# A change to a kernel

A Trainium2 kernel in Tile. Each change is traced through the code before it is run; then its result is given, and at the end why.

## The inputs

From the reference program:

~~~python
D_MODEL = 1024
BATCH = 1
SEQ = 256
DEPTH = 2
N_A = DEPTH // 2
N_B = DEPTH - N_A
CONV_WIDTH = 31
N_HEADS = 8
HEAD_DIM = 64
V_DIM = 2 * HEAD_DIM
QK_WIDTH = 2 * N_HEADS * HEAD_DIM
V_WIDTH = N_HEADS * V_DIM
N_BUCKETS = 32
MAX_DISTANCE = 128
Q_BLOCK = 128
N_EXPERTS = 16
N_GROUPS = 4
EXPERTS_PER_GROUP = N_EXPERTS // N_GROUPS
TOP_K = 2
D_EXPERT = 512
ALPHA = (2.0 * DEPTH) ** 0.25
BETA = (8.0 * DEPTH) ** -0.25
LN_EPS = 1e-5
DEPTH_2 = 1
N_META = 16
SSD_HEAD_DIM = 64
SSD_INNER = D_MODEL
SSD_HEADS = SSD_INNER // SSD_HEAD_DIM
SSD_GROUPS = 2
SSD_STATE = 128
SSD_CONV = 4
CHUNK = 128
SB_HEAD_DIM = 64
SB_WIDTH = D_MODEL
SB_HEADS = SB_WIDTH // SB_HEAD_DIM
MIX_WIDTH = SSD_INNER + SB_WIDTH
D_FF = 256 * ((8 * D_MODEL // 3 + 255) // 256)
FFN_CONV = 3
EPS = 1e-6
XBC_WIDTH = SSD_INNER + 2 * SSD_GROUPS * SSD_STATE
OFF_Z = 0
OFF_XBC = OFF_Z + SSD_INNER
OFF_DT = OFF_XBC + XBC_WIDTH
OFF_Q = OFF_DT + SSD_HEADS
OFF_K = OFF_Q + SB_WIDTH
OFF_V = OFF_K + SB_WIDTH
def setup_inputs(seed=0):
    out = dict(first_inputs(seed))
    for name, value in second_inputs(seed + 1).items():
        if name != "x":
            out[name + "_2"] = value
    return out
def setup_inputs(seed=0):
    import zlib
    import numpy as np
    out = dict(_drawn_inputs(seed))
    spreads = {}
    factors = {'b_subln_g': 2.852, 'ssd_conv_b_2': 6.832, 'ffn_conv_b_2': 8.0}
    for name, (base, spread) in spreads.items():
        noise = np.random.default_rng([zlib.crc32(name.encode()), seed]).standard_normal(out[name].shape)
        drawn = base * np.exp(spread * noise) if base else spread * noise
        out[name] = __import__('jax').numpy.asarray(drawn.astype(out[name].dtype))
    for name, factor in factors.items():
        out[name] = (out[name] * factor).astype(out[name].dtype)
    return out
~~~

## The kernel

This version passes the check below. Parts that the changes do not touch are left out, as marked.

~~~python
import math
from contextlib import ExitStack
import ml_dtypes
import numpy as np
import concourse.bass as bass
import concourse.tile as tile
from concourse import mybir
F32 = mybir.dt.float32
FR = mybir.dt.float32r
BF16 = mybir.dt.bfloat16
I32 = mybir.dt.int32
AF = mybir.ActivationFunctionType
ALU = mybir.AluOpType
AX = mybir.AxisListType
P = 128
D = 1024
KT = D // P
T = 256
TB = T // P
DEPTH = 2
CW = 31
NH = 8
N_BUCKETS = 32
MAX_DISTANCE = 128
NE = 16
NG = 4
EG = 4
DE = 512
CAP = 64
ALPHA = (2.0 * DEPTH) ** 0.25
LN_EPS = 1e-5
LAMBDA_INIT = 0.8 - 0.6 * math.exp(-0.3 * 1)
NMETA = 16
L = NMETA + T
SH = 16
EPS = 1e-6
DFF = 2816
FT = DFF // P
XT = 12
NEG = -1e30
# ... lines 41 to 53 stand in the diff
COLS = {
    "a": [("b_pw1", 16), ("w_dw", KT * CW), ("b_dw", KT), ("a_g", KT), ("a_b", KT)],
    "m": [("subln_g", 1), ("mix_g0", KT), ("mix_b0", KT), ("ffn_g0", KT), ("ffn_b0", KT), ("mix_g1", KT), ("mix_b1", KT),
          ("router_w", KT * NE)],
    "e": [("fin_g", KT), ("fin_b", KT), ("mix_pre", KT), ("cw", XT * 4), ("cb", XT), ("ssd_g", KT), ("sb_g", KT), ("mix_post", KT),
          ("ffn_pre", KT), ("fw", FT * 3), ("fb", FT), ("ssd_d", KT), ("w_dt", KT * 16)],
}
COL_AT = {}
for _g, _c in COLS.items():
    _n = 0
    for _name, _w in _c:
        COL_AT[_name] = (_g, _n)
        _n += _w
ROWS = [("b_pw2", D), ("mix_g0", D), ("mix_b0", D), ("ffn_g0", D), ("ffn_b0", D), ("mix_g1", D), ("mix_b1", D),
        ("ffn_post", D), ("router_b", NE), ("dt_bias", 16), ("a_log", 16), ("lam", 256)]
ROW_AT = {}
_n = 0
for _name, _w in ROWS:
    ROW_AT[_name] = (_n, _w)
    _n += _w
NROW = _n
def shape_constants():
    i = np.arange(P)
    tie = np.where(np.arange(4)[None, :] < np.arange(4)[:, None], 0.0, np.finfo(np.float32).tiny)
    last = np.ones((P, 3))
    last[:112, 2] = 0.0
    return {
        "m": {"ident": np.eye(P), "iota": np.broadcast_to(1 + np.arange(CAP), (P, CAP)), "tie": np.broadcast_to(tie.reshape(1, 16), (P, 16))},
        "mb": {"before": i[:, None] < i[None, :], "ones_b": np.ones((P, P))},
        "e": {"tri": i[:, None] <= i[None, :], "mean": np.full((P, P), 1.0 / D), "ntri": -(i[:, None] >= i[None, :]).astype(np.float32),
              "ones": np.ones((P, P)), "nones": -np.ones((P, P)), "last": last},
        "eb": {"ident_b": np.eye(P), "mgt": np.where(i[:, None] > i[None, :], NEG, 0.0), "mge": np.where(i[:, None] >= i[None, :], NEG, 0.0),
               "mge_last": np.where((i[:, None] >= i[None, 112:]) | (i[:, None] < 112), NEG, 0.0)},
    }
def bucket_onehot():
    m = np.arange(384)
    rel = 255 - m
    n = np.maximum(rel, 0)
    nf = np.maximum(n, 1).astype(np.float32)
    me = N_BUCKETS // 2
    large = me + (np.log(nf / np.float32(me)) / np.float32(math.log(MAX_DISTANCE / me)) * np.float32(N_BUCKETS - me)).astype(np.int32)
    large = np.minimum(large, N_BUCKETS - 1)
    b = np.where(n < me, n, large)
    oh = (b[None, :] == np.arange(N_BUCKETS)[:, None]) & (rel >= 0)[None, :]
    neg = np.where(rel >= 0, 0.0, NEG)[None, :]
    out = np.zeros((N_BUCKETS + 1, 384), np.float32)
    out[:N_BUCKETS] = oh
    out[N_BUCKETS:] = neg
    return out
CST, CST_AT = {}, {}
for _g, _c in shape_constants().items():
    _n = 0
    for _name, _v in _c.items():
        CST_AT[_name] = (_g, _n, _v.shape[1])
        _n += _v.shape[1]
    CST[_g] = np.concatenate([np.asarray(_v, np.float32) for _v in _c.values()], 1).astype(ml_dtypes.bfloat16 if _g.endswith("b") else np.float32)
def feat(v):
    v = np.asarray(v)
    return v.reshape(-1, P).T
def pack(I):
    g = {k: np.asarray(v) for k, v in I.items()}
    a = {}
    x = g["x"][0]
    a["x"] = x
    a["xT"] = x.T.reshape(KT, P, T).transpose(1, 0, 2)
    c = {}
    c["b_pw1"] = feat(g["a_b_pw1"][0])
    c["w_dw"] = g["a_w_dw"][0].T.reshape(KT, P, CW).transpose(1, 0, 2).reshape(P, -1)
    c["b_dw"] = feat(g["a_b_dw"][0])
    c["a_g"] = feat(g["a_ln_g"][0])
    c["a_b"] = feat(g["a_ln_b"][0])
    c["subln_g"] = g["b_subln_g"][0].reshape(P, 1)
    c["fin_g"] = feat(g["ln_ffn_g"][1])
    c["fin_b"] = feat(g["ln_ffn_b"][1])
    c["mix_pre"] = feat(g["mix_pre_g_2"][0])
    c["cw"] = g["ssd_conv_w_2"][0].T.reshape(XT, P, 4).transpose(1, 0, 2).reshape(P, -1)
    c["cb"] = feat(g["ssd_conv_b_2"][0])
    c["ssd_g"] = feat(g["ssd_norm_g_2"][0])
    c["sb_g"] = feat(g["sb_norm_g_2"][0])
# ... lines 133 to 142 left out
    c["router_w"] = g["router_w"].reshape(KT, P, NE).transpose(1, 0, 2).reshape(P, -1)
# ... lines 144 to 171 left out
    for l in range(DEPTH):
        us = []
        for p in range(NE // 2):
# ... lines 175 to 195 left out
class Net:
    LAG = LAGS[0]
    def __init__(self, tc, I, out, dbg=None):
        self.tc = tc
        self.nc = tc.nc
        self.I = I
# ... lines 202 to 205 left out
        self.live = []
# ... lines 207 to 211 left out
        self.held = {}
# ... lines 213 to 218 left out
        self.held[name] = pool.tile(list(src.shape), BF16 if name[-1] == "b" else F32, name=name)
        dma(self.held[name], src)
    def col(self, name, j=0, n=1):
        g, at = COL_AT[name]
        return self.held[f"cols_{g}"][:, at + j:at + j + n]
    def cst(self, name):
        g, at, n = CST_AT[name]
        return self.held[f"cst_{g}"][:, at:at + n]
    def row(self, name, pool, tag, late=False):
        at, n = ROW_AT[name]
# ... lines 229 to 235 left out
        return self.ps.tile([P, 512], F32, tag="ps", name=name)
    def pool(self, ctx, name, bufs, side="right", **k):
        return ctx.enter_context(self.tc.tile_pool(name=name, bufs=bufs, side=side, reuse_waits="tile", **k))
# ... lines 239 to 270 left out
    def open_ring(self, ctx, ring, n):
        self.flush()
# ... lines 273 to 276 left out
    def flush(self, lag=0):
        while len(self.used) > lag:
            r = self.used.pop(0)
            if r in self.rings and self.issued < len(self.plan) and self.retire.get(r, self.plan[self.issued][0]) == self.plan[self.issued][0]:
                self.issue(r)
    def half(self, nm, i, s):
        if not self.live:
            self.flush()
# ... lines 285 to 287 left out
        self.flush(self.LAG)
# ... lines 289 to 291 left out
    def after(self, ins, prev):
        self.tc.add_manual_dep(ins.ins, prev.ins.name, mybir.DependencyInfo(mybir.DependencyClass.NoSync, mybir.DependencyReason.DATA), reason="order")
        return ins
    def preload(self, table):
        a = self.nc.scalar
        i = a.preload_act_table_set(table) if isinstance(table, str) else a.preload_act_table(table)
        self.tc.keep_in_program_order(i)
    def warm(self, n):
        pw = self.bank("warm")
        for _ in range(n):
            m = self.nc.tensor.matmul(pw, self.warm_b, self.warm_b[:, 0:1].to_broadcast([P, 512]), start=True, stop=True)
# ... lines 303 to 317 left out
        mm(ps, lh, rh, start=first, stop=False)
        mm(ps, lh, rl, start=False, stop=False)
        mm(ps, ll, rh, start=False, stop=last)
    def rsqrt(self, v, shape, name):
# ... lines 322 to 324 left out
        yi = y.bitcast(I32)
        nc.vector.tensor_scalar(yi, v.bitcast(I32), 1, None, op0=ALU.arith_shift_right)
# ... lines 327 to 332 left out
    def rsqrt_wide(self, pm, y, n, name):
# ... lines 334 to 336 left out
        if name == "mix":
            nc.scalar.activation(y, pm, AF.Ln, bias=self.eps)
        nc.vector.tensor_scalar(v, pm, EPS, None, op0=ALU.add)
        if name != "mix":
# ... lines 341 to 355 left out
    def normalize(self, src, dst, name, table=None):
# ... lines 357 to 366 left out
        if table:
            self.preload(table)
# ... lines 369 to 388 left out
    def build(self, phases="ABCDE"):
        tc, nc = self.tc, self.nc
        self.order(phases)
        with ExitStack() as ctx:
# ... lines 393 to 399 left out
            self.preload(AF.Sigmoid)
            self.warm(W["start"])
# ... lines 402 to 422 left out
            self.flush()
            c3.close()
            self.warm(W["f0"])
            self.normalize(src, xs, "f0")
# ... lines 427 to 434 left out
            self.flush()
# ... lines 436 to 440 left out
            if "E" in phases:
                self.warm(W["f1"])
                self.normalize(src, xs, "f1")
# ... lines 444 to 446 left out
    def inject(self, name):
        xs = [self.act.tile([P, D], F32, tag=f"xacc{tb}", name=f"inj_{name}{tb}") for tb in range(TB)]
# ... lines 449 to 466 left out
    def rel_bias(self, pool):
# ... lines 468 to 477 left out
        nc.scalar.dma_start(self.vecd, vec.unsqueeze(1).to_broadcast([NH, P, 384]))
# ... lines 479 to 486 left out
    def phase_a(self, late, early, c3):
# ... lines 488 to 513 left out
        def diags():
            n = 0
            for i in range(NPE):
                for k in range(0, CW, TAPS):
                    t = e4.tile([P, 2, TAPS, P], FR, tag="dg", name=f"dg{i}_{k}")
                    at, m = i * CW + k, min(TAPS, CW - k)
                    for s, w in enumerate((wch.bitcast(F32), wcl)):
# ... lines 521 to 525 left out
                        else:
                            nc.gpsimd.tensor_tensor(t[:, s, :m], self.ident.unsqueeze(1).to_broadcast([P, m, P]),
                                                    w[:, at:at + m].unsqueeze(2).to_broadcast([P, m, P]), ALU.mult)
# ... lines 529 to 540 left out
        res = [self.act.tile([P, D], F32, tag=f"xacc{tb}", name=f"res{tb}") for tb in range(TB)]
# ... lines 542 to 574 left out
        self.preload("natural_log_exp_and_others")
# ... lines 576 to 581 left out
                nc.tensor.transpose(halves[tb][j // 4][:, j % 4 * P:(j % 4 + 1) * P], y[:, j, tb * P:(tb + 1) * P], self.ident)
        self.warm(W["a"])
        self.normalize(halves, n, "a", AF.Silu)
        early.close()
        self.open_ring(c3, "ring3", RING3[0])
        self.open_ring(c3, "ring5", RING3[1])
        sh = a.tile([P, KT, T], FR, tag="ah", name="sh")
        sl = a.tile([P, KT, T], FR, tag="al", name="sl")
        def evac(j, pt):
            s = a2.tile([P, T], F32, tag="sil", name=f"sil{j}")
            nc.scalar.activation(s, pt, AF.Silu, bias=self.col("a_b", j), scale=self.col("a_g", j))
            nc.vector.tensor_copy(sh[:, j], s)
            nc.vector.tensor_tensor(sl[:, j], s, sh[:, j].bitcast(F32), ALU.subtract)
        self.to_fm(n, evac, "s")
        for tb in range(TB):
            self.tc.keep_in_program_order(nc.vector.scalar_tensor_tensor(res[tb], res[tb], ALPHA, bp2, op0=ALU.mult, op1=ALU.add))
        self.preload("natural_log_exp_and_others")
        self.proj_q("pw2", range(4), sh, sl, lo=nc.gpsimd, done= lambda tb, nh, pp: nc.vector.tensor_tensor(
            res[tb][:, nh * 512:(nh + 1) * 512], pp, res[tb][:, nh * 512:(nh + 1) * 512], ALU.add))
        self.rows[0] = self.mix_rows(0)
        self.warm(W["l0"])
        self.norm_rows(res, "l0", AF.Sigmoid)
        late.close()
        self.open_ring(c3, "ring4", RING4)
        return res
    def proj_q(self, nm, units, ah, al, done, pp=None, lo=None):
        pp = pp or [[self.bank(f"{nm}_{tb}{nh}") for nh in range(2)] for tb in range(TB)]
        k0 = 0
        for u in units:
            w = self.unit(nm, u)
            hl = {}
            steps = [(kk, tb, nh) for kk in range(2) for tb in range(TB) for nh in range(2)]
            if u == KT // 2 - 1:
                steps.sort(key=lambda x: x[1:])
            for kk, tb, nh in steps:
                if kk not in hl:
                    hl[kk] = self.split_half(w, kk, lo=lo if not k0 else None)
                    k0 += 1
                wh, wl = hl[kk]
                k = 2 * u + kk
                s = slice(nh * 512, nh * 512 + 512)
                t = slice(tb * P, tb * P + P)
                self.mm3(pp[tb][nh], ah[:, k, t], al[:, k, t], wh[:, s], wl[:, s], k == 0, k == KT - 1)
                if k == KT - 1:
                    done(tb, nh, pp[tb][nh])
        return pp
    def mix_rows(self, l, late=True):
        return [self.row(f"mix_{c}{l}", self.yy, t, late) for c, t in (("g", "yh"), ("b", "yl"))]
    def moe(self, l, n, gname, bname, last_rings, rows):
        nc = self.nc
        with ExitStack() as ctx:
            b1 = self.pool(ctx, f"mb1_{l}", 1)
            b2 = self.pool(ctx, f"mb2_{l}", 2)
            self.LAG = LAGS[1]
            self.retire = {r: f"moe{l}" for r in last_rings}
            xacc = n
            x1 = [self.act.tile([P, D], F32, tag=f"x{tb}", name=f"x1_{l}{tb}") for tb in range(TB)]
            g_row, b_row = rows
            half = b1.tile([P, KT // 2, T], F32, tag="xe", name=f"x1T{l}")
            x1T = [half[:, 0:2], half[:, 2:4]] + [b1.tile([P, 2, T], F32, tag=t, name=f"x1T{l}{t}") for t in ("S", "sT")]
            def evac(j, pt):
                d = x1T[j // 2][:, j % 2]
                if j // 2 % 2 == 0:
                    nc.vector.tensor_scalar(d, pt, self.col(gname, j), self.col(bname, j), op0=ALU.mult, op1=ALU.add)
                else:
                    nc.scalar.activation(d, pt, AF.Identity, bias=self.col(bname, j), scale=self.col(gname, j))
            self.to_fm(n, evac, f"x1T{l}")
            lg = self.bank(f"lg{l}")
            affT = b1.tile([NE, T], F32, tag="h", name=f"affT{l}")
            rw = self.col("router_w", 0, KT * NE).rearrange("p (k e) -> p k e", k=KT)
            for k in range(KT):
                nc.tensor.matmul(lg[:NE, :T], rw[:, k], x1T[k // 2][:, k % 2], start=k == 0, stop=k == KT - 1)
            nc.scalar.activation(affT, lg[:NE, :T], AF.Sigmoid)
            pa = self.bank(f"aff{l}")
            for tb in range(TB):
                nc.tensor.transpose(pa[:, tb * NE:(tb + 1) * NE], affT[:, tb * P:(tb + 1) * P], self.ident[:NE, :NE])
            aff = pa[:, :TB * NE].rearrange("p (t e) -> p t e", t=TB)
            self.warm(W["lg"])
            for tb, eng in enumerate((nc.vector, nc.gpsimd)):
# ... lines 661 to 668 stand in the diff
                st = sts[:, p % 2]
                for tb in range(TB):
                    nc.vector.tensor_tensor(st[:, tb], self.cst("iota").unsqueeze(1).to_broadcast([P, 2, CAP]),
                                            posm[:, tb, 2 * p:2 * p + 2].unsqueeze(2).to_broadcast([P, 2, CAP]), ALU.is_equal)
                return st
            def gather(p, st):
                xe = b1.tile([P, KT, P], F32, tag="xe", name=f"xe{l}{p}")
                for h in range(2):
                    px = self.bank(f"px{l}{p}{h}").rearrange("p (k s) -> p k s", k=4)
                    for k in range(4):
                        c = slice((4 * h + k) * P, (4 * h + k + 1) * P)
                        for tb in range(TB):
                            nc.tensor.matmul(px[:, k], x1[tb][:, c], st[:, tb].rearrange("p e s -> p (e s)"), start=tb == 0, stop=tb == TB - 1)
                    if h:
                        nc.scalar.activation(xe[:, 4 * h:4 * h + 4], px, AF.Copy)
                    else:
                        nc.vector.tensor_copy(xe[:, 4 * h:4 * h + 4], px)
                return xe
            def slots(p, st):
                pt = self.bank(f"pst{l}{p}")
                sT = sTs[:, p % 2]
                gc = b2.tile([P, 1], F32, tag="gc", name=f"gc{l}{p}")
                for tb in range(TB):
                    nc.tensor.transpose(pt[:, tb * P:(tb + 1) * P], st[:, tb].rearrange("p e s -> p (e s)"), self.ident)
                for e in range(2):
                    for tb in range(TB):
                        nc.tensor.matmul(pt[64 * e:64 * e + 64, TB * P:TB * P + 1], st[:, tb, e], gates[:, tb, 2 * p + e:2 * p + e + 1], start=tb == 0, stop=tb == TB - 1)
                nc.vector.tensor_copy(sT, pt[:, :TB * P].rearrange("p (t s) -> p t s", t=TB))
                nc.vector.tensor_copy(gc, pt[:, TB * P:TB * P + 1])
                return sT, gc
            def col2(ps, a, b, ra, rb, first, last):
                nc.tensor.matmul(ps[0:64], a, ra, start=first, stop=last)
                self.upped = nc.tensor.matmul(ps[64:128], b, rb, start=first, stop=last)
            def two_halves(i, s, k):
                return [self.half(f"moe{l}", i + e, s).rearrange("p (k n) -> p k n", k=k) for e in range(2)]
            def up(p, q, xe, name):
                ps = self.bank(f"{name}{l}{p}")
                for h in range(2):
                    for s in range(2):
                        wa, wb = two_halves(12 * p + 4 * q + 2 * h, s, 2)
                        for kk in range(2):
                            k = 4 * h + 2 * s + kk
                            col2(ps, xe[:, k, 0:64], xe[:, k, 64:128], wa[:, kk], wb[:, kk], k == 0, k == KT - 1)
                return ps
            def combine(yh, yl, sT, p, last=None, tbs=range(TB)):
                pin = (lambda ins: self.after(ins, self.upped)) if last and p < 7 else lambda ins: None
                for tb in tbs:
                    for nh in range(2):
                        pc = last[tb][nh] if last else self.bank(f"pc{l}{p}{tb}{nh}")
                        s = slice(nh * 512, nh * 512 + 512)
                        pin(nc.tensor.matmul(pc, sT[:, tb], yh[:, s], start=not last, stop=False))
                        pin(nc.tensor.matmul(pc, sT[:, tb], yl[:, s], start=False, stop=not last or p == 7))
# ... lines 721 to 728 stand in the diff
            def split(tb, high, low, eng):
                xh, xl = [self.act.tile([P, D], FR, tag=t, name=f"x{c}_{l}{tb}") for c, t in (("h", high), ("l", low))]
                nc.scalar.activation(xh, xacc[tb], AF.Copy)
                eng.tensor_tensor(xl, xacc[tb], xh.bitcast(F32), ALU.subtract)
                return xh, xl
            def residual(tb, xh, xl):
                for nh in range(2):
                    s = slice(nh * 512, (nh + 1) * 512)
                    nc.tensor.matmul(sums[tb][nh], identr, xh[:, s], start=True, stop=False)
                    nc.tensor.matmul(sums[tb][nh], identr, xl[:, s], start=False, stop=False)
            for p in range(8):
                if p == 7:
                    parts = split(0, "x0", "x1", nc.gpsimd)
                pg = up(p, 0, xe, "pg")
                if p == 7:
                    sums = [[self.bank(f"sum{l}{tb}{nh}") for nh in range(2)] for tb in range(TB)]
                    residual(0, *parts)
                    parts = split(1, "xacc0", "x0", nc.vector)
                pu = up(p, 1, xe, "pu")
                if p == 7:
                    residual(1, *parts)
                h = b1.tile([P, DE], F32, tag="h", name=f"h{l}{p}")
                nc.scalar.activation(h, pg, AF.Silu)
                if p == 7:
                    self.preload("natural_log_exp_and_others")
                nc.vector.tensor_tensor(h, h, pu, ALU.mult)
# ... lines 755 to 766 stand in the diff
                    combine(*prev, sums, [0])
                pt = self.bank(f"pht{l}{p}").rearrange("p (k s) -> p k s", k=4)
                for k in range(4):
                    nc.tensor.transpose(pt[:, k], h[:, k * P:(k + 1) * P], self.ident)
                hT = b1.tile([P, 4, P], F32, tag="h", name=f"hT{l}{p}")
                nc.scalar.activation(hT[:, 0:2], pt[:, 0:2], AF.Copy)
                nc.vector.tensor_copy(hT[:, 2:4], pt[:, 2:4])
                if prev:
                    combine(*prev, sums, [1] if sums else range(TB))
                py = [self.bank(f"py{l}{p}{nh}") for nh in range(2)]
                for hh in range(2):
                    for kk in range(2):
                        wa, wb = two_halves(12 * p + 8 + 2 * hh, kk, 1)
                        k = 2 * hh + kk
                        for nh in range(2):
                            s = slice(nh * 512, nh * 512 + 512)
                            col2(py[nh], hT[:, k, 0:64], hT[:, k, 64:128], wa[:, 0, s], wb[:, 0, s], k == 0, k == 3)
                yh = self.yy.tile([P, D], FR, tag="yh", name=f"yh{l}{p}")
                yl = self.yy.tile([P, D], FR, tag="yl", name=f"yl{l}{p}")
                for nh in range(2):
                    s = slice(nh * 512, nh * 512 + 512)
                    nc.scalar.activation(yh[:, s], py[nh], AF.Copy, scale=gc)
                    nc.vector.scalar_tensor_tensor(yl[:, s], py[nh], gc, yh[:, s].bitcast(F32), op0=ALU.mult, op1=ALU.subtract)
                prev = (yh, yl, sT, p)
            combine(*prev, sums)
            if f"y{2 * l + 1}0" in self.dbg:
                for tb in range(TB):
                    t = self.act.tile([P, D], F32, tag=f"xacc{tb}", name=f"d_{l}{tb}")
                    for nh in range(2):
                        nc.vector.tensor_copy(t[:, nh * 512:(nh + 1) * 512], sums[tb][nh])
                    self.dump(f"y{2 * l + 1}{tb}", t)
        self.LAG = LAGS[0]
        return [self.act.tile([P, D], F32, tag=f"xacc{tb}", name=f"y_{l}{tb}") for tb in range(TB)], sums
    def rank(self, pool, v, n, name):
        nc = self.nc
        g = v.shape[1]
        vi = v.unsqueeze(2).to_broadcast([P, g, n, n])
        vj = v.unsqueeze(3).to_broadcast([P, g, n, n])
        tie = self.cst("tie").rearrange("p (j i) -> p j i", j=4)[:, :n, :n].unsqueeze(1).to_broadcast([P, g, n, n])
        d = pool.tile([P, g, n, n], F32, tag="h", name=f"rkd_{name}")
        nc.vector.tensor_tensor(d, vi, vj, ALU.subtract)
        nc.vector.tensor_tensor(d, d, tie, ALU.is_ge)
        rk = pool.tile([P, g, n], F32, tag=f"rk{g}", name=f"rk_{name}")
        nc.vector.tensor_reduce(rk, d, AX.X, ALU.add)
        return rk
    def route(self, l, b1, aff):
        nc = self.nc
        t1 = lambda name, shape, dt=F32, tag=None: b1.tile(shape, dt, tag=tag or name, name=f"{name}{l}")
        sel = t1("sel", [P, TB * NG, EG])
        nc.vector.tensor_tensor(sel.rearrange("p (t g) e -> p t (g e)", t=TB), aff, self.rbias.unsqueeze(1).to_broadcast([P, TB, NE]), ALU.add)
        rk = self.rank(b1, sel, EG, f"e{l}")
        top = t1("top", [P, TB * NG, EG])
        nc.vector.scalar_tensor_tensor(sel, rk, 1.5, sel, op0=ALU.is_lt, op1=ALU.mult)
        gs = t1("gs", [P, TB, NG])
        nc.vector.tensor_reduce(gs.rearrange("p t g -> p (t g)"), sel, AX.X, ALU.add)
        nc.vector.tensor_scalar(top, rk, 1.5, None, op0=ALU.is_lt)
        rg = self.rank(b1, gs, NG, f"g{l}")
        mask = t1("mask", [P, TB, NE], tag="sel")
        maskb = t1("maskb", [P, TB, NE], BF16)
        for m in (maskb, mask):
            nc.vector.scalar_tensor_tensor(m.rearrange("p t (g e) -> p (t g) e", g=NG), rg.rearrange("p t g -> p (t g)").unsqueeze(2).to_broadcast([P, TB * NG, EG]),
                                           0.5, top, op0=ALU.is_lt, op1=ALU.mult)
        pp = self.bank(f"pos{l}")
        nc.tensor.matmul(pp[:, 0:16], self.cst("before"), maskb[:, 0], start=True, stop=True)
        nc.tensor.matmul(pp[:, 16:32], self.cst("ones_b"), maskb[:, 0], start=True, stop=False)
# ... lines 832 to 856 stand in the diff
            w = self.yy.tile([P, D], F32, tag="yl", name="ovw")[:, :512]
            nc.sync.dma_start(w, units[bass.ds(p * 12 + i, 1), :, kk * 512:(kk + 1) * 512].rearrange("o p n -> p (o n)"))
# ... lines 859 to 864 stand in the diff
                    pt = self.bank("ovt").rearrange("p (k s) -> p k s", k=4)
                    for k in range(4):
                        nc.tensor.transpose(pt[:, k], x1[tb][:, (4 * h + k) * P:(4 * h + k + 1) * P], self.ident)
                    nc.vector.tensor_copy(xT[:, 4 * h:4 * h + 4], pt)
                with tc.For_i(0, NE // 2) as p:
                    for s in range(2):
                        pq = []
                        for q in range(2):
                            ps = self.bank(f"ov{q}")
                            for k in range(KT):
                                nc.tensor.matmul(ps, xT[:, k], chunk(p, 4 * q + 2 * (k // 4) + s, k % 4), start=k == 0, stop=k == KT - 1)
                            pq.append(ps)
                        hh = self.yy.tile([P, 2, DE], F32, tag="yh", name="ovh")
                        h, hT = hh[:, 0], hh[:, 1].rearrange("p (k s) -> p k s", k=4)
                        nc.scalar.activation(h, pq[0], AF.Silu)
                        nc.vector.tensor_tensor(h, h, pq[1], ALU.mult)
                        pt = self.bank("ovt").rearrange("p (k s) -> p k s", k=4)
                        for k in range(4):
                            nc.tensor.transpose(pt[:, k], h[:, k * P:(k + 1) * P], self.ident)
                        nc.vector.tensor_copy(hT, pt)
                        for nh in range(2):
                            ps = self.bank("ovy")
                            for k in range(4):
# ... lines 888 to 894 stand in the diff
        nc = self.nc
        late, early = ExitStack(), ExitStack()
        a = self.pool(late, "pcl", 1)
        self.wsp = self.pool(late, "wspc", 3)
        e1 = self.pool(early, "pce", 1)
        if self.vecd is None:
            self.rel_bias(e1)
        e2 = self.pool(early, "pce2", 2)
        e4 = self.pool(early, "pce4", 4)
        g_row = self.row("ffn_g0", self.yy, "yh")
        b_row = self.row("ffn_b0", self.yy, "yl")
        top = ExitStack()
        ex = self.pool(top, "pcx", 1)
        xh = ex.tile([P, KT, T], FR, name="cxh")
        xl = ex.tile([P, KT, T], FR, name="cxl")
        def evac(j, pt):
            t = e4.tile([P, 384], F32, tag="e", name=f"xt{j}")[:, :T]
            self.moved = nc.scalar.activation(t, pt, AF.Identity, bias=self.col("ffn_b0", j), scale=self.col("ffn_g0", j))
            nc.vector.tensor_copy(xh[:, j], t)
            (nc.gpsimd if j in (1, 3, 5) else nc.vector).tensor_tensor(xl[:, j], t, xh[:, j].bitcast(F32), ALU.subtract)
        w0 = self.unit("wk", 0)
        ahead = [self.split_half(w0, 0, nc.gpsimd, self.rooted), self.split_half(w0, 1, nc.vector, self.scaled)]
        self.to_fm(n, evac, "x2T")
        first = [(nc.vector, self.moved)]
        lp = self.row("lam", e1, "lam").rearrange("p (a b d) -> p a b d", a=2, b=2)
        lpp = e1.tile([P, 2, 64], F32, name="lpp")
        le = self.tiny.tile([P, 2], F32, tag="le", name="le")
        nlam = e1.tile([P, 1], F32, name="nlam")
        gl = e1.tile([P, 1], F32, name="gl")
        xacc = n
        def dense(nm, u, done):
            w = None if ahead else self.unit(nm, u)
            if nm == "wk":
                pb = self.bank(f"{nm}{u}").rearrange("p (s t) -> p s t", s=2)
            for s in range(2):
                if nm == "wq":
                    pb = {s: self.bank(f"{nm}{u}{s}")[:, :T]}
                wh, wl = [t.rearrange("p (k m) -> p k m", k=KT) for t in (ahead.pop(0) if ahead else self.split_half(w, s, *first.pop() if first else ()))]
                for k in range(KT):
                    self.mm3(pb[:, s] if nm == "wk" else pb[s], wh[:, k], wl[:, k], xh[:, k], xl[:, k], k == 0, k == KT - 1)
                if nm == "wq":
                    done(s, pb[s])
            if nm == "wk":
                done(slice(0, 2), pb)
        V = [e1.tile([P, D], F32, name=f"V{tb}") for tb in range(TB)]
        def values(nh):
            pp = [self.bank(f"wv{nh}{tb}") for tb in range(TB)]
            for u in range(2):
                w = self.unit("wv", 2 * nh + u)
                for s in range(2):
                    wh, wl = [t.rearrange("p (k m) -> p k m", k=2) for t in self.split_half(w, s)]
                    for kk in range(2):
                        k = 4 * u + 2 * s + kk
                        for tb in range(TB):
                            t = slice(tb * P, tb * P + P)
                            self.mm3(pp[tb], xh[:, k, t], xl[:, k, t], wh[:, kk], wl[:, kk], k == 0, k == KT - 1)
            for tb in range(TB):
                nc.scalar.activation(V[tb][:, nh * 512:(nh + 1) * 512], pp[tb], AF.Copy)
        def project(u):
            kq = []
            for nm in ("wk", "wq"):
                t = e2.tile([P, 2, T], F32, tag=nm, name=f"{nm}T{u}")
                dense(nm, u, lambda s, pb: nc.scalar.activation(t[:, s], pb, AF.Copy))
                kq.append(t)
            return kq
        def bias(u):
            bt = e2.tile([P, 2, 256], F32, tag="bt", name=f"bt{u}")
            nc.scalar.dma_start(bt, bass.AP(tensor=self.vecd.tensor, offset=self.vecd.offset + 2 * u * P * 384 + P - 1, ap=[[383, P], [P * 384, 2], [1, 256]]))
            return bt
        def scores(u, kt, qt):
            bt = bias(u)
            pbs = {}
            for b in range(2):
                for hh in range(2):
                    pbs[hh, b] = self.bank(f"sc{u}{hh}{b}")
                for q in range(2):
                    for hh in range(2):
                        r = slice(64 * hh, 64 * hh + 64)
                        pb = pbs[hh, b]
# ... lines 974 to 980 left out
            for b in range(2):
                for hh in range(2):
# ... lines 983 to 987 left out
                    nc.vector.tensor_reduce(m[:, 0:1], e[:, :256], AX.X, ALU.max, negate=True)
                    nc.vector.tensor_reduce(m[:, 1:2], e[:, 256:], AX.X, ALU.max, negate=True)
# ... lines 990 to 1012 left out
        def attend(u, pTs):
# ... lines 1014 to 1027 left out
            nc.vector.tensor_tensor(o.rearrange("p q h d -> p (q h) d"), po.rearrange("p q h d -> p (q h) d"),
                                    r.unsqueeze(2).to_broadcast([P, 4, P]), ALU.mult)
# ... lines 1030 to 1040 left out
        nc.vector.tensor_reduce(le, lpp, AX.X, ALU.add)
# ... lines 1042 to 1047 left out
        for tb in range(TB):
            self.tc.keep_in_program_order(nc.vector.scalar_tensor_tensor(xacc[tb], n[tb], ALPHA, g_row, op0=ALU.mult, op1=ALU.mult))
            nc.vector.scalar_tensor_tensor(xacc[tb], b_row, ALPHA, xacc[tb], op0=ALU.mult, op1=ALU.add)
# ... lines 1051 to 1058 left out
        t1 = flipped(1, p1)
        p2 = scores(2, *kq)
        o1 = attend(1, t1)
# ... lines 1062 to 1064 left out
        top.close()
# ... lines 1066 to 1069 left out
        add = lambda tb, nh, pp: nc.vector.tensor_tensor(
            xacc[tb][:, nh * 512:(nh + 1) * 512], pp, xacc[tb][:, nh * 512:(nh + 1) * 512], ALU.add)
        pp = self.proj_q("wo", range(0, 1), oh, ol, add)
        finish(2, o2)
        t3 = flipped(3, p3)
        self.proj_q("wo", range(1, 2), oh, ol, add, pp)
        o3 = attend(3, t3)
        self.proj_q("wo", range(2, 3), oh, ol, add, pp)
# ... lines 1078 to 1080 left out
        self.proj_q("wo", range(3, 4), oh, ol, add, pp)
        self.rows[1] = self.mix_rows(1, False)
        self.warm(W["l1"])
        self.norm_rows(xacc, "l1", AF.Sigmoid)
        late.close()
        self.open_ring(c3, "ring4", RING4)
        return xacc
    def second(self, n):
        tc, nc = self.tc, self.nc
        self.flush()
# ... lines 1091 to 1110 left out
    def mixer(self, ctx, n, hT, xih, xil, e1):
# ... lines 1112 to 1151 left out
        def dense(done, at=0, n=L, nm="win", rhs=None):
# ... lines 1153 to 1167 left out
        def conv(t, dst):
            def done(pb):
# ... lines 1170 to 1176 left out
                st["silu"] = nc.scalar.activation(dst, dst, AF.Silu)
# ... lines 1178 to 1209 left out
        def ssd_dt():
# ... lines 1211 to 1222 left out
            v.tensor_tensor(x, pd[:, :3 * SH].rearrange("p (c h) -> p c h", c=3), st["rt"].unsqueeze(2).to_broadcast([P, 3, SH]), ALU.mult)
            v.tensor_tensor(x, x, db.unsqueeze(1).to_broadcast([P, 3, SH]), ALU.add)
# ... lines 1225 to 1236 left out
            v.tensor_tensor(dt, dt, self.cst("last").unsqueeze(2).to_broadcast([P, 3, SH]), ALU.mult)
            self.tc.keep_in_program_order(nc.scalar.activation(al, al, AF.Exp))
            v.scalar_tensor_tensor(Adt, dt, -1.0, al.unsqueeze(1).to_broadcast([P, 3, SH]), op0=ALU.mult, op1=ALU.mult)
            self.dump("dt", dt)
        def ssd_decay():
            pa = self.bank("pacs")
            W = 3 * SH
            mm(pa[:, 0:W], tri, Adt.rearrange("p c h -> p (c h)"), start=True, stop=True)
            mm(pa[:, W:W + 2 * SH], ones, Adt[:, 0:2].rearrange("p c h -> p (c h)"), start=True, stop=True)
            v3 = lambda a, b: pa[:, a:b].rearrange("p (c h) -> p c h", h=SH)
            nc.vector.tensor_scalar(nA, v3(0, W), -1.0, None, op0=ALU.mult)
            nc.vector.tensor_tensor(dec, v3(W, W + 2 * SH), nA[:, 0:2], ALU.add)
            nc.vector.tensor_copy(cdec, pa[:, W + SH:W + 2 * SH])
# ... lines 1250 to 1277 left out
        def xtrans(j):
# ... lines 1279 to 1283 left out
            nc.vector.tensor_tensor(Xdt[:, :, s].rearrange("p c (h d) -> p c h d", h=2), px[:, :3 * P].rearrange("p (c h d) -> p c h d", c=3, h=2),
                                    dt[:, :, hs].unsqueeze(3).to_broadcast([P, 3, 2, 64]), ALU.mult)
        def xdecay(j):
            s = slice(j * P, (j + 1) * P)
            hs = slice(2 * j, 2 * j + 2)
            for c in range(2):
                nc.gpsimd.tensor_tensor(Xdd[c][:, s].rearrange("p (h d) -> p h d", h=2), Xdt[:, c, s].rearrange("p (h d) -> p h d", h=2),
                                        dec[:, c, hs].unsqueeze(2).to_broadcast([P, 2, 64]), ALU.mult)
        prev = [self.act.tile([P, D], F32, tag=f"xacc{c}", name=f"prev{c}") for c in range(2)]
        def states(g):
# ... lines 1294 to 1297 left out
            nc.scalar.activation(prev[0][:, s], ps[0], AF.Copy)
            v3 = lambda t: t.rearrange("p (h d) -> p h d", h=8)
            nc.vector.tensor_tensor(v3(prev[1][:, s]), v3(ps[0]), cdec[:, 8 * g:8 * g + 8].unsqueeze(2).to_broadcast([P, 8, 64]), ALU.mult)
            nc.vector.tensor_tensor(prev[1][:, s], ps[1], prev[1][:, s], ALU.add)
        tiles = [(8, BC[:, 0]), (9, BC[:, 1]), (10, BC[:, 2]), (11, BC[:, 3])] + [(t, xs[:, t]) for t in range(KT)]
# ... lines 1303 to 1345 left out
        def ssd_head(h):
# ... lines 1347 to 1352 left out
            if i == 0:
                yd[j] = self.bank(f"yd{j}")
                for c, (q, w) in enumerate(QC[1:]):
                    mm(yd[j][:, q + YO:q + YO + w], prev[c][:, j * P:(j + 1) * P], BC[:, 2 + g, q + M0:q + M0 + w], start=True, stop=True)
# ... lines 1357 to 1378 left out
        def sb_scores(h):
# ... lines 1380 to 1383 left out
            add = dict(start=False, stop=True, skip_group_check=True)
# ... lines 1385 to 1399 left out
        def sb_sum(h, e):
            z = zs[h]
            add = dict(start=False, stop=True, skip_group_check=True)
# ... lines 1403 to 1406 left out
            mm(z[:, N1 - N2:N1 + N2].rearrange("p (r n) -> p r n", r=2)[:, :, N2 - N3:], nones, e[:, N1 + N2:].unsqueeze(1).to_broadcast([P, 2, N3]), **add)
# ... lines 1408 to 1423 left out
        def zdone(j):
            def done(pb):
# ... lines 1426 to 1428 left out
                st["silu"] = nc.scalar.activation(zf, zf, AF.Silu)
# ... lines 1430 to 1457 left out
        self.preload(AF.Silu)
# ... lines 1459 to 1491 left out
    def plan_next(self):
        if not self.live:
            self.flush()
        nm, i = self.live[0][:2]
        return nm, i
    def ffn(self, hT, mixT, e1):
        nc = self.nc
        with ExitStack() as ctx:
            f1 = self.pool(ctx, "f1", 1)
# ... lines 1501 to 1504 left out
            g_row = self.row("ffn_post", f1, "g_row")
            rm = f1.tile([P, NM], F32, name="rm")
            rf = f1.tile([P, NM], F32, name="rf")
            self.warm(W["mix"])
            self.rsqrt_wide(self.pmm, rm, NM, "mix")
# ... lines 1510 to 1515 left out
            sums = [f1.tile([P, NM], F32, name=f"sqa_f{i}") for i in range(2)]
# ... lines 1517 to 1561 left out
            def rms_f():
# ... lines 1563 to 1567 left out
                self.preload(AF.Gelu_apprx_tanh)
# ... lines 1569 to 1580 left out
            def finish(tb):
                ss = self.tiny.tile([P, 2], F32, tag="fss", name=f"fss{tb}")
                o = f1.tile([P, D], F32, tag=f"o{tb}", name=f"o{tb}")
# ... lines 1584 to 1617 left out
    I = {}
    for name, v in arrays.items():
        I[name] = nc.dram_tensor(f"in_{name}", v.shape, mybir.dt.from_np(v.dtype), kind="ExternalInput").ap()
# ... lines 1621 to 1625 left out
~~~

## The check

Each version is built for the chip and then run in the instruction-level simulator with its race detector on. The run must end, and the outputs must be finite and agree with the reference within bounds. A version can fail by a data race, a semaphore race, a deadlock, NaN or inf, wrong values, a read of memory that it has not written, or a refusal by the build. The simulator fills memory that was never written with NaN and refuses most reads of bytes that still belong to an earlier tile. Tile gives a tile its slot at its first write; tiles of one tag take their slots in the order in which the code first writes them, while other ready work may be reordered; a deadlock over slots is found when the kernel is built.

## Change 1, to the kernel above

~~~diff
--- before.py
+++ after.py
@@ -41,13 +41,12 @@
 RING2 = 16
 RING3 = (4, 8)
 RING4 = 8
-W = dict(start=20, a=16, l0=16, lg=9, pos=(5, 8), f0=22, f1=22, l1=18, mix=20)
+W = dict(start=20, a=16, l0=16, lg=9, pos=(4, 6), f0=22, f1=22, l1=18, mix=20)
 CONV_PE = (5, 6, 7)
 TAPS = 4
 POOL_LO = (4, 11)
 DIAGS = 5
 LO_DVE = 4
-OVER = 2
 LAGS = (6, 2, 2)
 M0 = NMETA - 2
 NM = L - M0
@@ -661,8 +660,7 @@
                 self.affine(eng, x1[tb], n[tb], g_row, b_row)
             for tb in range(TB):
                 self.tc.keep_in_program_order(nc.scalar.activation(xacc[tb], x1[tb], AF.Copy, scale=ALPHA))
-            posm, weights = self.route(l, b1, aff)
-            self.preload(AF.Silu)
+            posm, nmax, weights = self.route(l, b1, aff)
             sts = b1.tile([P, 2, TB, 2, CAP], F32, tag="S", name=f"S{l}")
             sTs = b1.tile([P, 2, TB, P], FR, tag="sT", name=f"sT{l}")
             def select(p):
@@ -721,8 +719,10 @@
                         if not last:
                             nc.vector.tensor_tensor(xacc[tb][:, s], pc, xacc[tb][:, s], ALU.add)
             st = select(0)
+            self.overflow(l, b1, x1, weights, nmax, xacc)
+            self.preload(AF.Silu)
             xe = gather(0, st)
-            gates, gov, nmax = weights()
+            gates = weights(False)
             prev = sums = None
             identr = b1.tile([P, P], FR, name=f"identr{l}")
             nc.vector.tensor_copy(identr, self.ident)
@@ -755,12 +755,6 @@
                 sT, gc = slots(p, st)
                 if p < 7:
                     st = select(p + 1)
-                if p == OVER:
-                    if prev:
-                        combine(*prev)
-                        prev = None
-                    self.flush()
-                    self.overflow(l, b1, x1, gov, nmax, xacc)
                 if p < 7:
                     xe = gather(p + 1, st)
                 if sums:
@@ -832,25 +826,26 @@
         nc.tensor.matmul(pp[:, 16:32], self.cst("before"), maskb[:, 1], start=False, stop=True)
         nc.tensor.matmul(pp[:, 32:48], self.cst("ones_b"), maskb[:, 0], start=True, stop=False)
         nc.tensor.matmul(pp[:, 32:48], self.cst("ones_b"), maskb[:, 1], start=False, stop=True)
+        nmf = t1("nmf", [P, 1])
+        nc.vector.tensor_reduce(nmf, pp[:, 32:48], AX.X, ALU.max)
+        nmax = t1("nmax", [P, 1], I32)
+        nc.vector.tensor_copy(nmax, nmf)
         posm = t1("posm", [P, TB, NE])
         nc.vector.scalar_tensor_tensor(posm, pp[:, 0:32].rearrange("p (t e) -> p t e", t=TB), 1.0, mask, op0=ALU.add, op1=ALU.mult)
         self.warm(W["pos"][l])
-        def weights():
+        gates = t1("gates", [P, TB, NE])
+        nc.vector.tensor_tensor(gates, aff, mask, ALU.mult)
+        def weights(over):
             gsum = t1("gsum", [P, TB])
-            gates = t1("gates", [P, TB, NE])
-            nc.vector.tensor_tensor(gates, aff, mask, ALU.mult)
+            w = t1("gov", [P, TB, NE], tag="top") if over else gates
             nc.vector.tensor_reduce(gsum, gates, AX.X, ALU.add)
             nc.vector.reciprocal(gsum, gsum)
-            nc.vector.tensor_tensor(gates, gates, gsum.unsqueeze(2).to_broadcast([P, TB, NE]), ALU.mult)
-            gov = t1("gov", [P, TB, NE], tag="top")
-            nc.vector.scalar_tensor_tensor(gov, posm, CAP + 0.5, gates, op0=ALU.is_gt, op1=ALU.mult)
-            nmf = t1("nmf", [P, 1])
-            nc.vector.tensor_reduce(nmf, pp[:, 32:48], AX.X, ALU.max)
-            nmax = t1("nmax", [P, 1], I32)
-            nc.vector.tensor_copy(nmax, nmf)
-            return gates, gov, nmax
-        return posm, weights
-    def overflow(self, l, b1, x1, gov, nmax, xacc):
+            nc.vector.tensor_tensor(w, gates, gsum.unsqueeze(2).to_broadcast([P, TB, NE]), ALU.mult)
+            if over:
+                nc.vector.scalar_tensor_tensor(w, posm, CAP + 0.5, w, op0=ALU.is_gt, op1=ALU.mult)
+            return w
+        return posm, nmax, weights
+    def overflow(self, l, b1, x1, weights, nmax, xacc):
         nc, tc = self.nc, self.tc
         units = self.I[f"moe{l}"]
         def chunk(p, i, kk):
@@ -859,6 +854,7 @@
             return w
         count = nc.values_load(nmax[0:1, 0:1], min_val=0, max_val=T)
         with tc.If(count > CAP):
+            gov = weights(True)
             for tb in range(TB):
                 xT = b1.tile([P, KT, P], F32, tag="xe", name="ovx")
                 for h in range(2):
@@ -888,7 +884,7 @@
                                 nc.tensor.matmul(ps, hT[:, k], chunk(p, 8 + 2 * (k // 2) + s, 2 * (k % 2) + nh), start=k == 0, stop=k == 3)
                             x = xacc[tb][:, nh * 512:(nh + 1) * 512]
                             nc.vector.scalar_tensor_tensor(x, ps, gov[:, tb, s:s + 1], x, op0=ALU.mult, op1=ALU.add)
-                    sh = b1.tile([P, NE - 2], F32, tag="sel", name="ovsh")
+                    sh = b1.tile([P, NE - 2], F32, tag="h", name="ovsh")
                     nc.vector.tensor_copy(sh, gov[:, tb, 2:])
                     nc.vector.tensor_copy(gov[:, tb, :NE - 2], sh)
     def attention(self, n, c3):
~~~

### Trace

1. The diff, in order.
- `W["pos"]` goes from (5, 8) to (4, 6): fewer warm matmuls into a scratch bank. `OVER` is removed.
- In `moe`, `route` returns `posm, nmax, weights`. `preload(AF.Silu)` moves behind the overflow.
- `overflow` is called after `select(0)` and before `gather(0)`, and takes `weights`. Later `gates = weights(False)`.
- The `p == OVER` block goes: `combine(*prev)`, `prev = None`, `self.flush()`, `overflow`.
- In `route`, `nmf` and `nmax` come before `posm`, and `gates = aff * mask` is computed eagerly. `weights(over)` writes `gsum`, then `gov` (tag "top") or `gates` in place.
- `overflow` makes `gov` inside the `If`. `ovsh` changes from tag "sel" to tag "h".

2. Are all names bound? `nmax` is returned by `route`, passed on, and read by `values_load`. `gov` is bound as the first line under `tc.If`, before `gov[:, tb, s:s + 1]`. `slots` closes over `gates`, assigned before the first `slots(0, st)` in the p loop. `select(0)` uses only `posm`, `sts` and the iota. The only printed use of `OVER` is the removed `if p == OVER`. All are bound.

3. The count. `nmf` is the maximum over `pp[:, 32:48]`, 16 PSUM columns written by the two `ones_b` matmuls. The second uses start=False, stop=True, and the reduce follows it in the code. It has one PSUM input on VectorE, which is legal. `tensor_copy(nmax, nmf)` converts to I32. Each expert takes at most one slot per token, so the count is at most 256 = `max_val=T`. The writer of `nmax` precedes `values_load`.

4. Does the new arithmetic match? Old: gates/gsum, then `gov = (posm > 64.5) * gates`. New, over=True: `w = gates * (1/gsum)` with `gates` still raw, then `w = (posm > 64.5) * w`. The last operation reads and writes the same elements at the same positions. The values are the same as before. `gates` is not altered in the `If`, so `weights(False)` starts from raw gates on both the taken and skipped paths, and normalises once. If the branch had written `w` into `gates`, the second call would start from gates masked by `posm > 64.5`; `w = ... if over else gates` closes that. The factor `gsum` is a sum of sigmoids of selected experts, so it is positive.

5. `gates` reads `aff`, which is bank `aff{l}`, and `mask` in SBUF: one PSUM input. Among the banks in hand there are aff, pos and a warm bank. The read now comes before the `If`, so no `aff` or `pos` read is left hanging over the overflow's bank requests. That relaxes PSUM pressure.

6. Tag "top", b1 with one slot. `top` is written by `tensor_scalar(top, rk, 1.5, ...)` and last read by the two mask operations. `gov` first writes the slot inside the `If`, later in the code. Both shapes are 2*16 = 32 floats. `gov` is made outside the `For_i`, so the shift `gov[:, tb, :NE - 2] = sh` carries across the eight trips: trip p reads columns 0 and 1, and after the shift these hold experts 2p+2 and 2p+3. A row tb is shifted only in its own pass, so tb=1 starts unshifted. Columns 14 and 15 keep old values: trip 7 has columns 0 and 1 equal to the original 14 and 15 after seven shifts of 2. Correct.

7. Tag "gsum", one slot, two tiles: one in the `If`, one after. The first is last read by the `w` multiplication in the branch, and the second is written after the block. Could allocating inside a branch and reusing outside break? `ovx` under tag "xe" already has this form in the kernel, with `gather` taking the slot afterwards, and the block is scheduled as a unit. The repeated name `gsum{l}` is like "ovt", which is also created repeatedly.

8. Tag "h" for `ovsh`. Its occupants before are `affT` (read by the two transposes feeding `aff`) and the two `rkd` tiles (read by their own reductions). The next is `h{l}0`, after `up(0, ...)`. At the old place the silu product `h` was alive across the overflow, so "h" would have been a cycle there; now nothing in that tag is alive. The size is 56 bytes against 2048.

9. Tag "xe". The holder is `half` (x1T chunks 0 to 3), last read by the lg matmuls, which precede `route`. Then `ovx` for tb=0, `ovx` for tb=1, and `xe{l}0` from `gather(0)`. Had `gather(0)` stood in front, its tile would have been alive through the `If` and the slot would deadlock; the diff puts `self.overflow(...)` before `xe = gather(0, st)`.

10. Tags "yh" and "yl" in `self.yy`. They held `g_row` and `b_row`, whose printed readers are the `affine` calls before `route`. `ovw` and `ovh` come later. The removed `combine(*prev)` had freed yh/yl of the previous expert pair; no such pair exists before p=0. This holds whether those tags have one slot or more.

11. `xacc`. The two `activation(xacc[tb], x1[tb], AF.Copy, scale=ALPHA)` writes precede the overflow, which adds into xacc, and the combines of p=0 to 5 add later. Addition order changes only in rounding. `x1[tb]` is read in the overflow and later by `gather`; the split tags "x0" and "x1" are overwritten only at p=7.

12. Removed `self.flush()`. Does a ring refill depend on it? `half` still calls `self.flush(self.LAG)`, so pending refills are issued in plan order, only later. A refill waits on readers earlier in the code; refills pending at the `If` are simply traced after it. The bodies of `issue` and `open_ring` are partly left out; no printed line ties the `If` to an empty `used`.

13. Loop after the removal. p=0: prev None, no combine. p=1: `combine(*prev, sums, range(TB))` with sums None adds y0. p=2 now combines y1 in the normal place. p=7: sums exist, so `combine(*prev, sums, [0])`, then `[1]`, then the final one. Each pair is combined exactly once.

14. Activation tables. The branch runs `AF.Silu` with Silu no longer preloaded. The Trainium skill's ScalarE page says a missing function gives garbage without a fault, but that the compiler back end places a load before each activation that needs one. After the block, `self.preload(AF.Silu)` runs on both paths before `activation(h, pg, AF.Silu)`. The evacuation in `gather` is `AF.Copy`, a filler present in every set. How the builder here inserts the load in the branch is not printed; this is a residual risk only.

15. Weighing. No tag is held across its next first write, `gates` is normalised once, and combines are complete. The riskiest new access is `gov` under tag "top" and the double `gsum` around the `If`; it is closed by `top` having its last reader in the mask loop, and by `weights(False)` being traced after the block. The version is forecast to pass.

Verdict before the run: it passes the check (chance of passing: 84 in 100).

### Result

The version passed the check.

## Why change 1 passed

A near version deadlocked:

~~~text
DeadlockException: Deadlock detected!
Tile ov0_1863 (needed by I-1851, BassTileLoopBlock from kernel.py::866) is waiting for a slot of tag 'ps' of pool 'ps' (bufs=8); only 1 of that tag's slots is held (by aff0_1753), but this control-flow block can't start until as many are free as its body uses.
If the tiles on a line above must be live at the same time, raise bufs= for their tag or give some of them another tag.
  line 1619, in kernel: with tile.TileContext(nc) as tc:
~~~

From that version to this one:

~~~diff
--- before.py
+++ after.py
@@ -42,5 +42,5 @@
 RING3 = (4, 8)
 RING4 = 8
-W = dict(start=20, a=16, l0=16, lg=9, pos=(5, 8), f0=22, f1=22, l1=18, mix=20)
+W = dict(start=20, a=16, l0=16, lg=9, pos=(4, 6), f0=22, f1=22, l1=18, mix=20)
 CONV_PE = (5, 6, 7)
 TAPS = 4
@@ -834,16 +834,15 @@
         nc.vector.scalar_tensor_tensor(posm, pp[:, 0:32].rearrange("p (t e) -> p t e", t=TB), 1.0, mask, op0=ALU.add, op1=ALU.mult)
         self.warm(W["pos"][l])
+        gates = t1("gates", [P, TB, NE])
+        nc.vector.tensor_tensor(gates, aff, mask, ALU.mult)
         def weights(over):
             gsum = t1("gsum", [P, TB])
-            gates = t1("gates", [P, TB, NE])
-            nc.vector.tensor_tensor(gates, aff, mask, ALU.mult)
+            w = t1("gov", [P, TB, NE], tag="top") if over else gates
             nc.vector.tensor_reduce(gsum, gates, AX.X, ALU.add)
             nc.vector.reciprocal(gsum, gsum)
-            nc.vector.tensor_tensor(gates, gates, gsum.unsqueeze(2).to_broadcast([P, TB, NE]), ALU.mult)
+            nc.vector.tensor_tensor(w, gates, gsum.unsqueeze(2).to_broadcast([P, TB, NE]), ALU.mult)
             if over:
-                gov = t1("gov", [P, TB, NE], tag="top")
-                nc.vector.scalar_tensor_tensor(gov, posm, CAP + 0.5, gates, op0=ALU.is_gt, op1=ALU.mult)
-                return gov
-            return gates
+                nc.vector.scalar_tensor_tensor(w, posm, CAP + 0.5, w, op0=ALU.is_gt, op1=ALU.mult)
+            return w
         return posm, nmax, weights
     def overflow(self, l, b1, x1, weights, nmax, xacc):
~~~

The easiest place to break was the PSUM bank of `aff`. In both versions `self.overflow(...)` now stands before `gates = weights(False)`. In the near version `weights(over)` itself ran `nc.vector.tensor_tensor(gates, aff, mask, ALU.mult)`, so the call after the overflow still had to read `aff`, and its bank stayed held across the block.

The message names the holder, `aff0_1753`, and the waiter, `ov0_1863`, needed by a `BassTileLoopBlock`. One trip of the `For_i` body asks for ten banks: `ov0`, `ov1`, `ovt` and two `ovy`, for each of two `s`. With `bufs=8`, likely all eight must be free, and the held one left seven. The reader that would free it writes a second `gates` tile, and the first is written inside the `If`; tiles of one tag take their slots in the order in which the code first writes them, so this reader comes after the block, and neither could go first.

This version multiplies `aff` by `mask` in `route`, before the `If`. Both calls of `weights` then read only SBUF tiles (`gates`, and `posm` when `over` is true), and the separate `w` under tag "top" keeps `gates` raw for the second call. The deciding rule comes from the message: a control-flow block cannot start until as many slots are free as its body uses. Before change 1, `gates, gov, nmax = weights()` ran before the overflow and gave the same protection.

On a chip. No chip run of this version is shown, and a pass in the simulator leaves that open.

The trace in hindsight. The forecast was right. Step 5 decided it: the `aff` read "now comes before the `If`", leaving none over the overflow's bank requests. It called this only relaxed pressure, and step 15 ranked `gov` and `gsum` as riskiest; the near version's run points at `aff`. Step 9 used the same reasoning for tag "xe". The result settles, for the build and the check, the doubts over `gsum` around the `If` (step 7) and the removed `self.flush()` (step 12, resting on left-out lines). Step 14 left the table load in the branch open; whether any run took that branch is not shown.

To carry over. When a control-flow block is moved or a computation is made lazy around it, list every PSUM tile whose last reader comes after the block, and compare the free slots of that tag with what the block's body asks for.
